# A change to a kernel

A Trainium2 kernel in raw Bass for eight cores. Each change is traced through the code before it is run; then its result is given, and at the end why.

## The inputs

From the reference program:

~~~python
D_MODEL = 2048
BATCH = 4
SEQ = 2048
DEPTH = 1
N_META = 16
S5_WIDTH = 1024
S5_GROUP = 16
S5_GROUPS = S5_WIDTH // S5_GROUP
S5_STATE = 64
N_DIR = 2
CONV_WIDTH = 1024
CONV_K = 3
FFN_HIDDEN = ((math.ceil(8 * D_MODEL / 3) + 255) // 256) * 256
IN_COLS = S5_WIDTH + 3 * CONV_WIDTH + 2 * D_MODEL
RMS_EPS = 1e-6
DT_MIN = 1e-3
DT_MAX = 1e-1
LAM_RE_MAX = -1e-4
kernel_name = 'hybrid_s5_shortconv_gated_encoder_block'
def setup_inputs(seed: int = 0) -> dict:
    key = jax.random.key(seed)
    ks = jax.random.split(key, 32)
    f32 = jnp.float32
    G, P, Q = S5_GROUPS, S5_STATE, S5_GROUP
    def nrm(k, shape, scale):
        return jax.random.normal(k, shape, f32) * scale
    x = nrm(ks[0], (BATCH, SEQ, D_MODEL), 1.0)
    meta = nrm(ks[1], (N_META, D_MODEL), 1.0)
    g_mix_pre = 1.0 + nrm(ks[2], (DEPTH, D_MODEL), 0.02)
    g_mix_post = 1.0 + nrm(ks[3], (DEPTH, D_MODEL), 0.02)
    g_ffn_pre = 1.0 + nrm(ks[4], (DEPTH, D_MODEL), 0.02)
    g_ffn_post = 1.0 + nrm(ks[5], (DEPTH, D_MODEL), 0.02)
    w_in = nrm(ks[6], (DEPTH, D_MODEL, IN_COLS), D_MODEL ** -0.5)
    gate_b = nrm(ks[7], (DEPTH, 2 * D_MODEL), 0.01)
    n_idx = jnp.arange(P, dtype=f32)
    lam_re = -0.5 + nrm(ks[8], (DEPTH, N_DIR, G, P), 0.01)
    lam_im = math.pi * n_idx + nrm(ks[9], (DEPTH, N_DIR, G, P), 0.01)
    log_dt = jax.random.uniform(ks[10], (DEPTH, N_DIR, G), f32,
                                math.log(DT_MIN), math.log(DT_MAX))
    b_re = nrm(ks[11], (DEPTH, N_DIR, G, P, Q), (2.0 * Q) ** -0.5)
    b_im = nrm(ks[12], (DEPTH, N_DIR, G, P, Q), (2.0 * Q) ** -0.5)
    c_re = nrm(ks[13], (DEPTH, N_DIR, G, Q, P), (2.0 * P) ** -0.5)
    c_im = nrm(ks[14], (DEPTH, N_DIR, G, Q, P), (2.0 * P) ** -0.5)
    d_skip = nrm(ks[15], (DEPTH, S5_WIDTH), 1.0)
    w_glu = nrm(ks[16], (DEPTH, S5_WIDTH, S5_WIDTH), S5_WIDTH ** -0.5)
    b_glu = nrm(ks[17], (DEPTH, S5_WIDTH), 0.01)
    w_s_up = nrm(ks[18], (DEPTH, S5_WIDTH, D_MODEL), S5_WIDTH ** -0.5)
    conv_w = nrm(ks[19], (DEPTH, CONV_K, CONV_WIDTH), CONV_K ** -0.5)
    conv_b = nrm(ks[20], (DEPTH, CONV_WIDTH), 0.01)
    w_c_up = nrm(ks[21], (DEPTH, CONV_WIDTH, D_MODEL), CONV_WIDTH ** -0.5)
    w_o = nrm(ks[22], (DEPTH, D_MODEL, D_MODEL), D_MODEL ** -0.5)
    w_ffn_in = nrm(ks[23], (DEPTH, D_MODEL, 2 * FFN_HIDDEN), D_MODEL ** -0.5)
    w_ffn_out = nrm(ks[24], (DEPTH, FFN_HIDDEN, D_MODEL), FFN_HIDDEN ** -0.5)
    return {'x': x, 'meta': meta, 'g_mix_pre': g_mix_pre, 'g_mix_post': g_mix_post,
            'g_ffn_pre': g_ffn_pre, 'g_ffn_post': g_ffn_post, 'w_in': w_in, 'gate_b': gate_b,
            'lam_re': lam_re, 'lam_im': lam_im, 'log_dt': log_dt, 'b_re': b_re, 'b_im': b_im,
            'c_re': c_re, 'c_im': c_im, 'd_skip': d_skip, 'w_glu': w_glu, 'b_glu': b_glu,
            'w_s_up': w_s_up, 'conv_w': conv_w, 'conv_b': conv_b, 'w_c_up': w_c_up,
            'w_o': w_o, 'w_ffn_in': w_ffn_in, 'w_ffn_out': w_ffn_out}
~~~

## The kernel

This version passes the check below. Parts that the changes do not touch are left out, as marked.

~~~python
import math
from contextlib import ExitStack
import numpy as np
import ml_dtypes
import concourse.bass as bass
import concourse.mybir as mybir
from concourse.ap import AP
from concourse.bass_utils import run_bass_kernel_spmd
F32 = mybir.dt.float32
BF16 = mybir.dt.bfloat16
I32 = mybir.dt.int32
ALU = mybir.AluOpType
AF = mybir.ActivationFunctionType
D = 2048
NTOK = 1024
NROW = 2080
NCH = 260
FFN = 5632
NFC = FFN // 128
TWO_PI = 2.0 * math.pi
SIN_S = 1.0 - 1e-5
MAGIC = 1.5 * 2.0 ** 23
NCORES = 8
LO = 16512
HI = 229376
NPOS = (130, 258)
HELD = (0, 2, 4)
LATE = (6, 8, 12, 14)
EARLY = (1, 3, 5, 7, 9, 10, 11, 13, 15)
TABLE_SET = {AF.Sqrt: "sqrt", AF.Exp: "exp", AF.Gelu_apprx_tanh: "gelu", AF.Sin: "silu", AF.Tanh: "silu", AF.Silu: "silu"}
def mk(v, dims, off=0):
    return AP(v.tensor, v.offset + off, [list(v.ap[0])] + [list(d) for d in dims])
class Op:
    def __init__(self, idx, eng, fns, cost, deps, prio, dma, slot, table, lag):
        self.idx, self.eng, self.fns, self.cost, self.deps = idx, eng, fns, cost, deps
        self.prio, self.dma, self.slot, self.table, self.lag = prio, dma, slot, table, lag
        self.is_output = False
class Sched:
    ENG = ("pe", "act", "dve", "pool", "sp")
    DMA_RATE = 330e3
    PIECE = 8
    BASE = {"A": 0, "S": 100000, "M": 300000}
    BASE_D = {"pe": 200000, "act": 50000, "dve": 50000, "pool": 50000, "sp": 50000}
    def __init__(self, nc, stack):
        self.nc, self.stack = nc, stack
        self.eng = {"pe": nc.tensor, "act": nc.scalar, "dve": nc.vector, "pool": nc.gpsimd, "sp": nc.sync}
        self.ops = []
        self.last_w, self.readers, self.seen = {}, {}, set()
        self.inherit, self.touch, self.tiles = {}, {}, []
        self.stream = "A"
        self.sub = None
    def tile(self, name, shape, dtype, addr):
        nbytes = int(np.prod(shape[1:])) * (2 if dtype == BF16 else 4)
        lo, hi = addr, addr + nbytes
        assert LO + hi <= HI, ("SBUF overflow", name, hi)
        assert name not in self.touch, name
        self.inherit[name] = [n for (n, a, b) in self.tiles if a < hi and lo < b]
        self.touch[name] = set()
        self.tiles.append((name, lo, hi))
        return self.nc.alloc_sbuf_tensor_at(name, list(shape), dtype, offset=LO + addr)
    def add(self, eng, fns, cost, reads, writes, dma=None, slot=None, table=None, lag=0.0, early=0):
        idx = len(self.ops)
        deps = set()
        for k in list(reads) + list(writes):
            tn = k[0] if isinstance(k, tuple) else k
            if k not in self.seen:
                self.seen.add(k)
                for n in self.inherit.get(tn, ()):
                    deps |= self.touch[n]
            if tn in self.touch:
                self.touch[tn].add(idx)
        for k in reads:
            if k in self.last_w:
                deps.add(self.last_w[k])
            if isinstance(k, tuple) and k[0] == "ps":
                for r in self.readers.get(k, ()):
                    if self.ops[r].eng != eng:
                        deps.add(r)
        for k in writes:
            rd = self.readers.get(k, ())
            deps.update(rd)
            if k in self.last_w and not rd:
                deps.add(self.last_w[k])
        for k in reads:
            self.readers.setdefault(k, []).append(idx)
        for k in writes:
            self.last_w[k] = idx
            self.readers[k] = []
        base = self.BASE_D[eng] if self.stream == "D" else self.BASE[self.stream]
        if eng == "pe" and self.stream == "S":
            base = -50000
        prio = ((base + self.sub if self.sub is not None else base) - early, idx)
        self.ops.append(Op(idx, eng, fns, cost, deps, prio, dma, slot, table, lag))
        return self.ops[-1]
    def order(self):
        n = len(self.ops)
        users = [[] for _ in range(n)]
        left = [0] * n
        for o in self.ops:
            left[o.idx] = len(o.deps)
            for d in o.deps:
                users[d].append(o.idx)
        ready = {e: [] for e in self.ENG}
        at = [0.0] * n
        end = [0.0] * n
        for o in self.ops:
            if left[o.idx] == 0:
                ready[o.eng].append(o.idx)
        free = {e: 0.0 for e in self.ENG}
        dma_free = 0.0
        table = None
        out = []
        self.start_at = at
        while len(out) < n:
            best = None
            for e in self.ENG:
                if not ready[e]:
                    continue
                t = max(free[e], min(at[i] for i in ready[e]))
                i = min((i for i in ready[e] if at[i] <= t + 0.09), key=lambda i: self.ops[i].prio)
                t = max(t, at[i])
                if best is None or t < best[0]:
                    best = (t, i, e)
            t, i, e = best
# ... lines 125 to 130 left out
            free[e] = t + cost
            if o.dma is not None:
                s = max(t + cost, dma_free)
                dma_free = s + o.dma / self.DMA_RATE
# ... lines 135 to 137 left out
            at[i] = t
            out.append(i)
            for u in users[i]:
                left[u] -= 1
                lat = 0.25 if self.ops[u].eng != e else 0.0 if e == "pe" else 0.08
                at[u] = max(at[u], end[i] + lat + self.ops[u].lag)
                if left[u] == 0:
                    ready[self.ops[u].eng].append(u)
        self.model_end = max(end)
        return out
    def emit(self):
        seq = self.order()
        sem = {e: self.stack.enter_context(self.nc.semaphore("s_" + e)) for e in self.ENG}
# ... lines 151 to 154 left out
        def wait(e, src, val):
            if src == e and e == "pe":
                return
            if src not in cnt:
                val = dcnt[src]
            if known[e].get(src, 0) >= val:
                return
            known[e][src] = val
            self.eng[e].wait_ge(sem[src] if src in cnt else dsem[src], val)
        for i in seq:
# ... lines 165 to 172 left out
            if o.dma is not None:
                if o.slot not in dsem:
                    dsem[o.slot] = self.stack.enter_context(self.nc.semaphore("d_" + o.slot))
                    dcnt[o.slot] = 0
                dcnt[o.slot] += 16
                o.fns[0](self.eng[o.eng]).then_inc(dsem[o.slot], 16)
                where[i] = (o.slot, dcnt[o.slot])
            else:
                for f in o.fns:
                    ins = f(self.eng[o.eng])
                cnt[o.eng] += 1
                ins.then_inc(sem[o.eng], 1)
                where[i] = (o.eng, cnt[o.eng])
        for o in self.ops:
            if o.is_output:
                wait("sp", o.slot, 16)
        self.n_sems = len(dsem) + len(cnt)
    def dma(self, q, out, in_, nbytes, slot, reads=(), writes=(), is_output=False, lag=0.0):
        o = self.add(q, [lambda e: e.dma_start(out=out, in_=in_)], 1.0 if q == "pool" else 0.4, reads, writes, dma=nbytes, slot=slot, lag=lag)
        o.is_output = is_output
    def mms(self, items, reads, writes, lag=0.0):
        def one(o, l, r, st, sp):
            return lambda e: e.matmul(o, lhsT=l, rhs=r, start=st, stop=sp)
        n = self.PIECE if self.stream == "D" else len(items)
        for i in range(0, len(items), n):
            part = items[i:i + n]
            self.add("pe", [one(*it[:5]) for it in part], sum(max(0.025, it[5] / 2400.0 + 0.0025) for it in part), reads, writes, lag=lag)
    def transposes(self, items, reads, writes, early=100000):
        def one(o, i, idn):
            return lambda e: e.transpose(out=o, in_=i, identity=idn)
        self.add("pe", [one(*it) for it in items], 0.08 * len(items), reads, writes, early=early)
    def act(self, out, in_, func, n, reads, writes, bias=0.0, scale=1.0, accum=None):
        ap = (not isinstance(bias, float)) + (not isinstance(scale, float))
        cost = 0.19 + 0.09 * ap + n / 1200.0 + (0.19 if accum is not None else 0.0)
        kw = {} if accum is None else {"accum_out": accum}
        if func == AF.Copy and isinstance(scale, float) and scale == 1.0:
            fn = lambda e: e.copy(out=out, in_=in_)
        elif isinstance(bias, float) and bias == 0.0:
            fn = lambda e: e.activation(out=out, in_=in_, func=func, scale=scale, **kw)
        else:
            fn = lambda e: e.activation(out=out, in_=in_, func=func, bias=bias, scale=scale, **kw)
        self.add("act", [fn], cost, reads, writes, table=TABLE_SET.get(func))
    def tt(self, out, a, b, op, n, reads, writes, f=1.0):
        self.add("dve", [lambda e: e.tensor_tensor(out=out, in0=a, in1=b, op=op)], (n * f + 151) / 960.0, reads, writes)
    def stt(self, out, in0, scalar, in1, op0, op1, n, reads, writes):
        self.add("dve", [lambda e: e.scalar_tensor_tensor(out=out, in0=in0, scalar=scalar, in1=in1, op0=op0, op1=op1)],
                 (n + 151) / 960.0, reads, writes)
    def ts(self, out, in0, s1, s2, op0, op1, n, reads, writes, f=0.5):
        if s2 is None:
            fn = lambda e: e.tensor_scalar(out=out, in0=in0, scalar1=s1, scalar2=None, op0=op0)
        else:
            fn = lambda e: e.tensor_scalar(out=out, in0=in0, scalar1=s1, scalar2=s2, op0=op0, op1=op1)
        self.add("dve", [fn], (n * f + 151) / 960.0, reads, writes)
    def scan(self, out, d0, d1, n, reads, writes):
        self.add("dve", [lambda e: e.tensor_tensor_scan(out=out, data0=d0, data1=d1, initial=0.0, op0=ALU.mult, op1=ALU.add)],
                 (2 * n + 151) / 960.0, reads, writes)
    def copy(self, out, in_, n, reads, writes, f=1.0):
        self.add("dve", [lambda e: e.tensor_copy(out=out, in_=in_)], (n * f + 151) / 960.0, reads, writes)
    def memset(self, out, val, reads, writes):
        self.add("dve", [lambda e: e.memset(out, val)], 0.07, reads, writes)
    def fill(self, out, val, reads, writes):
        self.add("pool", [lambda e: e.memset(out, val)], 0.15, reads, writes)
    def recip(self, out, in_, reads, writes):
        self.add("dve", [lambda e: e.reciprocal(out=out, in_=in_)], 0.17, reads, writes)
    def rsum(self, out, in_, reads, writes):
        self.add("dve", [lambda e: e.tensor_reduce(out=out, in_=in_, axis=mybir.AxisListType.X, op=ALU.add)], 0.17, reads, writes)
def build_nc():
    nc = bass.Bass("TRN2", target_bir_lowering=False)
    with ExitStack() as stack:
        S = Sched(nc, stack)
        _program(nc, S)
        S.emit()
    print("model", round(S.model_end, 1), "us,", S.n_sems, "semaphores")
    return nc
def _program(nc, S):
    def din(name, shape, dt=F32):
        return nc.dram_tensor(name, list(shape), dt, kind="ExternalInput").ap()
    def scratch(name, shape, dt):
        return nc.dram_tensor(name, list(shape), dt, kind="Internal").ap()
    xseq = din("xseq", [NROW, D])
    lam_d = din("lam", [128, 192])
    pB_d = din("pB", [8, 128, 512])
# ... lines 255 to 258 left out
    gains_d = din("gains", [4, 128, D])
# ... lines 260 to 266 left out
    out_d = nc.dram_tensor("out", [NTOK, D], F32, kind="ExternalOutput").ap()
# ... lines 268 to 270 left out
    gs_d = scratch("gs_d", [16, 128, NTOK], F32)
    hs_d = scratch("hs_d", [NTOK, D], F32)
    ps = [nc.alloc_psum_tensor("ps%d" % i, [128, 512], F32) for i in range(8)]
    pools = {"s": [0, 1, 2, 3], "a": [4, 5], "t": [6, 7], "d": [4, 5, 6, 7], "all": list(range(8))}
    rr = {"s": 0, "a": 0, "t": 0, "d": 0, "all": 0}
    def bank(p):
        i = pools[p][rr[p] % len(pools[p])]
        rr[p] += 1
        return ps[i], ("ps", i)
    def flat(ap):
        n = len(ap.ap) - 1
        names = "abcdef"[:n]
        return ap.rearrange("p " + " ".join(names) + " -> p (" + " ".join(names) + ")")
    cb = S.tile("cb", [128, 464], BF16, 0)
    kpos = S.tile("kpos", [128, 260], F32, 928)
    vecs = S.tile("vecs", [128, 136], F32, 1984)
    hb = S.tile("hb", [128, 40], F32, 2528)
    small = S.tile("small", [128, 64], F32, 2688)
# ... lines 289 to 292 left out
    V_GB, V_BGLU, V_CW, V_CB, V_DSK = 0, 32, 40, 64, 72
    hT = S.tile("hT", [128, 16, 1026], BF16, 3072)
    XIN = [S.tile("xin%d" % i, [128, D], F32, a) for i, a in enumerate((35904, 44096, 52288, 197248))]
    xslot = lambda i: i if i < 4 else (i - 4) % 3
    gpre = S.tile("gpre", [128, D], F32, 60480)
    XS = [S.tile("xs%d" % i, [128, D], BF16, 68672 + 4096 * i) for i in range(2)]
    slot_of = lambda i: (0, 1, 4, 5)[i % 4] if i < 9 else i % 2 if i < 14 else i % 4
    wus = S.tile("wus", [128, 8, 16, 128], BF16, 76864)
    XSE = [S.tile("xs%d" % (4 + i), [128, D], BF16, 109632 + 4096 * i) for i in range(2)]
    XS = dict(enumerate(XS + [None, None] + XSE))
    hTf = S.tile("hTf", [128, 16, 512], BF16, 109632)
    ubuf = S.tile("ubuf", [128, 8, 8, 130], BF16, 126016)
    uedge = S.tile("uedge", [128, 8, 32], BF16, 142656)
    hTe = S.tile("hTe", [128, 16, 32], BF16, 143168)
    tiles = [("own", t) for t in range(6)] + [("edge", 0)] + [("own", t) for t in range(6, 8)] + [("far", t) for t in range(8)]
    def load_x(i):
        kind, t = tiles[i]
        xb, key = XIN[xslot(i)], ("xin%d" % xslot(i),)
        slot = "xin%d" % xslot(i)
        if kind == "edge":
            S.dma("sp", xb[0:16, :], xseq[0:16, :], 131072, slot, writes=[key + (0,)])
            S.dma("sp", xb[16:32, :], xseq[NROW - 16:NROW, :], 131072, slot, writes=[key + (1,)])
        else:
            r0 = 16 + 128 * t + (1024 if kind == "far" else 0)
            for h in range(2 if i == 3 else 1):
                c = slice(1024 * h, 1024 * h + 1024) if i == 3 else slice(0, D)
                S.dma("sp", xb[:, c], xseq[r0:r0 + 128, c], 524288 if i == 3 else 1048576, slot + "h" * h, writes=[key + (h,)] if i == 3 else [key + (0,), key + (1,)])
    g96 = S.tile("g96", [128, 128], F32, 208320)
    gpt = S.tile("gpt", [128, 128], BF16, 208832)
    expo = S.tile("expo", [128, 18 * 64], F32, 159808)
    lam = S.tile("lam_s", [128, 192], F32, 207552)
# ... lines 324 to 330 left out
    GP = [("gpt", q) for q in range(3)]
# ... lines 332 to 343 left out
    GPRE = [("gpre", w) for w in range(4)]
# ... lines 345 to 349 left out
    def norm(i):
        kind, t = tiles[i]
        P = 32 if kind == "edge" else 128
        xb, xk = XIN[xslot(i)], [("xin%d" % xslot(i), 0), ("xin%d" % xslot(i), 1)]
# ... lines 354 to 362 left out
        S.act(sc, sc, AF.Sqrt, 1, [ck], [ck], bias=1e-6, scale=1.0 / D)
# ... lines 364 to 396 left out
    def uproj(src, keys, j0, nj, far):
        off = 0 if far else 2
        for m in range(8):
            pb, pk = bank("a")
            w = 128 * nj
            S.mms([(pb[:, 0:w], wus[:, m, k, :], src[:, k, :], k == 0, k == 15, w) for k in range(16)],
                  [("wus", m)] + keys, [pk])
            S.act(ubuf[:, m, j0:j0 + nj, off:off + 128], pb[:, 0:w].rearrange("p (j n) -> p j n", j=nj), AF.Copy, w,
                  [pk], [("ubuf", m, j0 // 2 + q) for q in range(nj // 2)])
            if j0 + nj == 8:
                uout(m, far)
    def uout(m, far):
        S.dma("act", u_d[far, m], flat(ubuf[:, m, :, :]), 266240, "uo%d%d" % (far, m), reads=[("ubuf", m, q) for q in range(5)],
              writes=[("u_d", m, far)])
    def uedge_copy(far):
        src = mk(uedge[:], [[32, 8], [1, 8], [8, 2]], off=16 * far)
        dst = mk(ubuf[:], [[1040, 8], [130, 8], [1, 2]], off=128 * far)
        S.copy(dst, src, 128, ["uedge"], [("ubuf", m, 4) for m in range(8)])
# ... lines 415 to 440 left out
    S.stream = "S"
    for (dst, src, n, name) in ((lam, lam_d, 98304, "lam_s"), (vecs, vecs_d, 69632, "vecs"), (kpos, cf_d, 133120, "kpos")):
        S.dma("sp", dst[:], src, n, name, reads=[("small", 5)], writes=[name])
    tbK = S.tile("tbK", [128, 2, 18 * 64], F32, 146496)
    wtab = S.tile("wtab", [128, 2, 8 * 64], F32, 155712)
    sm = S.tile("sm", [128, 12, 64], F32, 208320)
    TT = [S.tile("tt%d" % i, [128, 18 * 64], F32, 172672 + 4608 * i) for i in range(6)]
    qi = S.tile("qi", [128, 18 * 64], I32, 172672 + 4608 * 6)
# ... lines 449 to 452 left out
    LRE, LIM, LDT = lam[:, 0:64], lam[:, 64:128], lam[:, 128:192]
    (s_lr, s_dt, s_ldt, s_th, s_zr, s_zi, s_den, s_t1, s_t2, s_t3, s_rho, s_phi) = range(12)
    def sv(i):
        return sm[:, i, :]
    def sk(i):
        return ("sm", i)
    NT = 18 * 64
    def range_reduce(r, x, q, n, keys):
        rk, xk, qk = keys
        S.ts(q, x, 1.0 / TWO_PI, None, ALU.mult, None, n, [xk], [qk])
        S.stt(r, q, -TWO_PI, x, ALU.mult, ALU.add, n, [qk, xk], [rk])
# ... lines 464 to 470 left out
    K_ = ["tt%d" % i for i in range(6)]
# ... lines 472 to 475 left out
    S.act(SS, T1, AF.Sin, NT, [K_[4]], [K_[2]], scale=SIN_S)
    S.act(T2, T1, AF.Abs, NT, [K_[4]], [K_[5]])
    S.act(CC, T2, AF.Sin, NT, [K_[5], ("small", 63)], [K_[3]], bias=halfpi, scale=-SIN_S)
    ARE, AIM = tbK[:, 0, :], tbK[:, 1, :]
# ... lines 480 to 500 left out
    WR, WI = wtab[:, 0, :], wtab[:, 1, :]
# ... lines 502 to 507 left out
    ASUM, WSUM = ARE[:, 512:1024], AIM[:, 512:1024]
# ... lines 509 to 515 left out
    S.stream = "A"
    for i in range(2, 4):
        XS[i] = S.tile("xs%d" % i, [128, D], BF16, 189056 + 4096 * i)
    for i in range(7, len(tiles)):
        stage_a(i)
    S.stream = "S"
    PT = S.tile("ptmp", [128, 2, 1024], F32, 159808)
    Wt = S.tile("Wt", [128, 2, 8, 128], BF16, 168000)
    M1 = [S.tile("M1_%d" % i, [128, 2, 8, 128], BF16, 172672 + 4096 * i) for i in range(2)]
    Mst = [S.tile("Mst%d" % i, [128, 2, 2, 4, 128], BF16, 180864 + 4096 * i) for i in range(2)]
    Vst = [S.tile("Vst%d" % i, [128, 2, 2, 4, 128], BF16, 189056 + 4096 * i) for i in range(2)]
    tA = S.tile("trA", [128, 1032], F32, 197248)
    tB = S.tile("trB", [128, 1032], F32, 201376)
    bsum = S.tile("bsum", [128, 2, 128], F32, 211392)
    PB = [S.tile("pB0", [128, 4, 128], F32, 205504), S.tile("pB1", [128, 4, 128], F32, 144192)]
    def prep1(b):
        p = b % 2
        pB, pk = PB[p], "pB%d" % p
# ... lines 534 to 542 left out
        BR, BI, CR, CI = range(4)
# ... lines 544 to 548 left out
        cs = lambda i: mk(bsum[:, i, :], [[16, 8], [0, 8], [1, 16]])
# ... lines 550 to 559 left out
    def prep2(b):
        p = b % 2
        WK = [("Wt", 0), ("Wt", 1)]
        MK = [("M1_%d" % p, 0), ("M1_%d" % p, 1)]
# ... lines 564 to 591 left out
    UB = [S.tile("Ub%d" % i, [128, 8, NCH], BF16, 57408 + 4160 * i) for i in range(2)]
    Xt = S.tile("Xt", [128, 2064], F32, 82112)
    Pt = S.tile("Pt", [128, 2064], F32, 82112 + 8256)
    Qt = S.tile("Qt", [128, 2064], F32, 82112 + 16512)
    CO = [S.tile("CO0", [128, 520], F32, 106880), S.tile("CO1", [128, 1032], F32, 108960)]
    SN = [S.tile("SN0", [128, 1040], F32, 113088), S.tile("SN1", [128, 2064], F32, 117248)]
    RH = [S.tile("RH0", [128, 520], F32, 125504), S.tile("RH1", [128, 1032], F32, 127584)]
    Gt = S.tile("Gt", [128, 2, 2, 4, 128], BF16, 131712)
    yt = S.tile("yt", [128, 8, 128], F32, 135808)
    GO = [S.tile("go%d" % i, [128, 8, 128], BF16, 139904 + 2048 * i) for i in range(2)]
    def load_u(b):
        ub = UB[b % 2]
        for far in range(2):
            for j in range(8):
                src = u_d[far, b].rearrange("(g c) (j n) -> j c g n", g=8, j=8)[j]
                S.dma("sp", ub[16 * j:16 * j + 16, :, 130 * far:130 * far + 130], src, 33280, "ub%d%d" % (far, b % 2), reads=[("u_d", b, far)],
                      writes=[("Ub%d" % (b % 2), j, far)])
    def ukeys(b):
        return [("Ub%d" % (b % 2), j, far) for j in range(8) for far in range(2)]
    def trig(b, d):
        NP = NPOS[d]
        W = 4 * NP
# ... lines 614 to 616 left out
        TK = [("trA", gq) for gq in range(4)]
# ... lines 618 to 626 left out
    def scan_stage(b, d):
        p = b % 2
        NP = NPOS[d]
        W = 4 * NP
# ... lines 631 to 643 left out
        XK = [("Xt", ri, gq) for ri in range(2) for gq in range(4)]
        PK = [("Pt", 0), ("Pt", 1)]
        SK = [("SN%d" % d, 0), ("SN%d" % d, 1)]
# ... lines 647 to 655 left out
        cs = mk(CO[d][:], [[0, 2], [NP, 4], [1, 128]], off=k0)
# ... lines 657 to 692 left out
    S.sub = 0
    prep1(0)
    prep2(0)
    S.sub = 9
# ... lines 697 to 700 left out
        S.sub = 10 * (b + 1)
# ... lines 702 to 712 left out
    S.sub = None
    S.stream = "D"
    WR_ = [S.tile("wr%d" % i, [128, 16, 128], BF16, 35904 + 4096 * i) for i in range(3)]
    xcs = S.tile("xcs", [128, 1280], F32, 48192)
    vv = S.tile("vv", [128, NTOK], F32, 53312)
    cv = S.tile("cv", [128, 8, NTOK], BF16, 65728)
    ring = [0]
    def wload(src, k=16):
        i = ring[0] % 3
        ring[0] += 1
        S.dma("pool", flat(WR_[i][:, 0:k, :]), src, k * 65536, "wr%d" % i, writes=[("wr%d" % i,)])
        return WR_[i], ("wr%d" % i,)
    HT = [("hT", t, h) for t in range(8) for h in range(2)]
    HALO = [("hT", 8), ("hT", 9)]
    S3 = [(0, 342), (342, 684), (684, 1026)]
    def xmap(lo, hi):
        if hi <= 1024:
            return [(lo, hi)]
        return [(lo, 1024), (1024, 1026)]
    for j in range(8):
# ... lines 733 to 746 left out
        ZK = [("xcs", lo, a) for (lo, hi) in S3 for (a, z) in xmap(lo, hi)]
        S.act(xcs[:, 1:128], xcs[:, 1024:1151], AF.Copy, 127, ZK, [("xcs", "lo")])
        S.act(xcs[:, 1152:1279], xcs[:, 129:256], AF.Copy, 127, ZK, [("xcs", "hi")])
        ZK += [("xcs", "lo"), ("xcs", "hi")]
        w0, w1, w2 = [vecs[:, V_CW + 8 * q + j:V_CW + 8 * q + j + 1] for q in range(3)]
        cbias = vecs[:, V_CB + j:V_CB + j + 1]
        wb, wk = wload(w_in[16 + j])
        S.act(vv[:], xcs[:, 128:1152], AF.Identity, NTOK, ZK + ["vecs"], ["vv"], bias=cbias, scale=w1)
        S.stt(vv[:], xcs[:, 0:1024], w0, vv[:], ALU.mult, ALU.add, NTOK, ZK + ["vv", "vecs"], ["vv"])
        S.stt(vv[:], xcs[:, 256:1280], w2, vv[:], ALU.mult, ALU.add, NTOK, ZK + ["vv", "vecs"], ["vv"])
        for blk in range(2):
            cs = slice(512 * blk, 512 * blk + 512)
            pb, pk = bank("d")
            S.mms([(pb[:, 0:512], wb[:, k, :], hT[:, k, cs], k == 0, k == 15, 512) for k in range(16)], [wk] + HT, [pk])
            S.tt(cv[:, j, cs], pb[:], vv[:, cs], ALU.mult, 512, [pk, "vv"], [("cv", j, blk)])
    CV = [[("cv", j, blk) for j in range(8)] for blk in range(2)]
    TC = [S.tile("tc%d" % i, [128, 512], F32, 48192 + 2048 * i) for i in range(2)]
    YS = [S.tile("ys%d" % i, [128, 512], F32, 52352 + 2048 * i) for i in range(2)]
    KEEP = list(zip(TC + YS, ("tc0", "tc1", "ys0", "ys1")))
    for m in range(16):
        wc, wck = wload(w_c_up[m], 8)
        wg, wgk = wload(w_in[48 + m])
        for blk in range(2):
            cs = slice(512 * blk, 512 * blk + 512)
            pc, pck = bank("d")
            S.mms([(pc[:], wc[:, k, :], cv[:, k, cs], k == 0, k == 7, 512) for k in range(8)], [wck] + CV[blk], [pck])
            pg, pgk = bank("d")
            S.mms([(pg[:], wg[:, k, :], hT[:, k, cs], k == 0, k == 15, 512) for k in range(16)], [wgk] + HT, [pgk])
            kt, kk = KEEP[(2 * m + blk) % 4]
            S.act(kt[:], pg[:], AF.Tanh, 512, [pgk, "hb"], [kk], bias=hb[:, 16 + m:17 + m], scale=0.5)
            S.stt(kt[:], kt[:], 1.0, pc[:], ALU.add, ALU.mult, 512, [kk, pck], [kk])
            S.dma("sp", yc_d[m][:, cs], kt[:], 262144, kk, reads=[kk], writes=[("yc_d", m, blk)], lag=2.0)
    for e, m in enumerate(EARLY):
        wg, wgk = wload(w_in[32 + m])
        for blk in range(2):
            cs = slice(512 * blk, 512 * blk + 512)
            pg, pgk = bank("d")
            S.mms([(pg[:], wg[:, k, :], hT[:, k, cs], k == 0, k == 15, 512) for k in range(16)], [wgk] + HT, [pgk])
            kt, kk = KEEP[(2 * e + blk) % 4]
            S.act(kt[:], pg[:], AF.Tanh, 512, [pgk, "hb"], [kk], bias=hb[:, m:m + 1], scale=0.5)
            S.dma("sp", gs_d[m][:, cs], kt[:], 262144, kk, reads=[kk], writes=[("gs_d", m, blk)], lag=2.0)
    HOLD = [S.tile("hold%d" % i, [128, 512], F32, 65728 + 2048 * i if i < 4 else 207040 + 2048 * (i - 4)) for i in range(6)]
    for h, m in enumerate(HELD):
        wg, wgk = wload(w_in[32 + m])
        for blk in range(2):
            cs = slice(512 * blk, 512 * blk + 512)
            pg, pgk = bank("d")
            S.mms([(pg[:], wg[:, k, :], hT[:, k, cs], k == 0, k == 15, 512) for k in range(16)], [wgk] + HT, [pgk])
            S.act(HOLD[2 * h + blk][:], pg[:], AF.Tanh, 512, [pgk, "hb"], ["hold%d" % (2 * h + blk)], bias=hb[:, m:m + 1], scale=0.5)
    S.stream = "M"
    wgl = S.tile("wgl", [128, 8, 1024], BF16, 144000)
    for kq in range(4):
        S.dma("pool", flat(wgl[:, 2 * kq:2 * kq + 2, :]), w_glu[:, 2048 * kq:2048 * kq + 2048], 1048576, "wgl%d" % kq,
              reads=[("gs_d", EARLY[kq + 2], 0)], writes=[("wgl", kq)])
    gT = S.tile("gT", [128, 8, 8, 128], BF16, 160384)
    for b in range(8):
        for g8 in range(8):
            src = g_d[b].rearrange("(i c) (g n) -> g c i n", i=8, g=8)[g8]
            q = "sp" if b < 7 else ("sp", "act", "pool")[g8 % 3]
            S.dma(q, gT[16 * g8:16 * g8 + 16, b, :, :], src, 32768, "gT%d%s" % (b, q), reads=[("g_d", b)], writes=[("gT", b, g8)])
    GK = [("gT", b, g8) for b in range(8) for g8 in range(8)]
    g3 = S.tile("g3", [128, 8, NTOK], BF16, 180416)
    YR = [S.tile("yr%d" % i, [128, 512], F32, 196800 + 2048 * i) for i in range(5)]
    WS = [S.tile("ws%d" % i, [128, 8, 128], BF16, 35904 + 2048 * i) for i in range(5)]
    WG = [S.tile("wg%d" % i, [128, 16, 128], BF16, 46144 + 4096 * i) for i in range(2)]
    TS = [S.tile("tsm%d" % i, [128, 512], F32, 54336 + 2048 * i) for i in range(4)]
    mgd = S.tile("mgd", [128, 16, NTOK], BF16, 82112)
    GS = [S.tile("gs%d" % i, [128, NTOK], F32, 164032 + 4096 * i) for i in range(2)]
    gT2 = gT[:].rearrange("p b i n -> p b (i n)")
    WK = [("wgl", kq) for kq in range(4)]
    def glu(m, blk, pb, pk, ks):
        S.mms([(pb[:], wgl[:, k, 128 * m:128 * m + 128], gT2[:, k, 512 * blk:512 * blk + 512], k == 0, k == 7, 512) for k in ks],
              WK + [("gT", k, g8) for k in ks for g8 in range(8)], [pk])
    first = {}
    for q, i in enumerate((4, 5, 6, 7, 0, 1, 2, 3)):
        first[q] = (ps[i], ("ps", i))
        glu(q // 2, q % 2, *first[q], range(6))
    for m in range(8):
        for blk in range(2):
# ... lines 826 to 832 left out
            S.act(TS[ti][:], pb[:], AF.Tanh, 512, [pk, "hb"], ["tsm%d" % ti], bias=hb[:, 32 + m:33 + m], scale=0.5)
            S.stt(g3[:, m, 512 * blk:512 * blk + 512], TS[ti][:], 1.0, gT2[:, m, 512 * blk:512 * blk + 512], ALU.add, ALU.mult, 512,
                  ["tsm%d" % ti] + GK, [("g3", m, blk)])
    G3 = [("g3", m, blk) for m in range(8) for blk in range(2)]
    for m in range(16):
        wi, gi = m % 5, LATE.index(m) % 2 if m in LATE else 0
        late = [("gT", 7, g8) for g8 in range(8)]
        S.dma("pool", flat(WS[wi][:]), w_s_up[m], 524288, "ws%d" % wi, reads=late if 2 <= m < 5 else [], writes=["ws%d" % wi])
        if m in EARLY:
            ei = EARLY.index(m) % 2
            gs, gk = GS[ei], ("gs%d" % ei,)
            S.dma("sp", gs[:], gs_d[m], 524288, "gs%d" % ei, reads=[("gs_d", m, 0), ("gs_d", m, 1)], writes=[gk])
        elif m in LATE:
            S.dma("pool", flat(WG[gi][:]), w_in[32 + m], 1048576, "wg%d" % gi, reads=late if m in LATE[:2] else [], writes=["wg%d" % gi])
        for blk in range(2):
            yi = (2 * m + blk) % 5
            S.dma("sp", YR[yi][:], yc_d[m][:, 512 * blk:512 * blk + 512], 262144, "yr%d" % yi, reads=[("yc_d", m, blk)], writes=["yr%d" % yi])
        for blk in range(2):
            cs = slice(512 * blk, 512 * blk + 512)
            ti = (2 * m + blk) % 4
            t, tk = TS[ti], "tsm%d" % ti
            if m in EARLY:
                src, sk_ = gs[:, cs], gk
            elif m in HELD:
                hi = 2 * HELD.index(m) + blk
                src, sk_ = HOLD[hi][:], "hold%d" % hi
            else:
                pg, pgk = bank("all")
                S.mms([(pg[:], WG[gi][:, k, :], hT[:, k, cs], k == 0, k == 15, 512) for k in range(16)], ["wg%d" % gi] + HT, [pgk])
                S.act(t[:], pg[:], AF.Tanh, 512, [pgk, "hb"], [tk], bias=hb[:, m:m + 1], scale=0.5)
                src, sk_ = t[:], tk
            pc, pck = bank("all")
            S.mms([(pc[:], WS[wi][:, k, :], g3[:, k, cs], k == 0, k == 7, 512) for k in range(8)], ["ws%d" % wi] + G3, [pck])
            S.stt(t[:], src, 1.0, pc[:], ALU.add, ALU.mult, 512, [sk_, pck], [tk])
            yi = (2 * m + blk) % 5
            S.stt(mgd[:, m, cs], t[:], 0.5, YR[yi][:], ALU.mult, ALU.add, 512, [tk, "yr%d" % yi], [("mgd", m, blk)])
    at_wo = lambda q: (73920, 78016, 65728, 69824)[q] if q < 4 else 114880 + 4096 * (q - 4)
    WO = [S.tile("wo%d" % q, [128, 4, 512], BF16, at_wo(q)) for q in range(16)]
    for nb in range(4):
        for kq in range(4):
            q = 4 * nb + kq
            after = ([("gs_d", EARLY[-3 + min(kq, 1)], 1)], [("g3", kq, 0)], [("mgd", 12 + kq, 0)], [("mgd", 15, 1)])[nb]
            S.dma("pool", flat(WO[q][:]), w_o[nb][:, 2048 * kq:2048 * kq + 2048], 1048576, "wo%d" % q, reads=after, writes=["wo%d" % q])
    gpost = S.tile("gpost", [128, D], F32, 164032)
    gfpre = S.tile("gfpre", [128, D], F32, 172224)
    S.dma("sp", gpost[:], gains_d[1], 1048576, "gpost", writes=["gpost"])
    S.dma("sp", gfpre[:], gains_d[2], 1048576, "gfpre", reads=[("mgd", 15, 0)], writes=["gfpre"])
    OS = [S.tile("os%d" % i, [128, D], F32, a) for i, a in enumerate((180416, 188608, 56384, 35904, 44096))]
    xr = S.tile("xr", [128, D], F32, 196800)
    XG = [S.tile("xg%d" % i, [128, D], BF16, a) for i, a in enumerate((204992, 52288))]
    hN = S.tile("hN", [128, 16, NTOK], BF16, 3072)
    ssq = S.tile("ssq", [128, 48], F32, 209088)
    sg = S.tile("sg", [128, 32], F32, 209280)
    sqo = S.tile("sqo", [128, 512], BF16, 209408)
    def rnorm(dst, dk, src, srck, bias):
        S.act(dst, src, AF.Sqrt, 1, srck, [dk], bias=bias, scale=1.0 / D)
        S.recip(dst, dst, [dk], [dk])
    def project(t, nb):
        os_, ok = OS[t % 5], "os%d" % (t % 5)
        pb, pk = bank("all")
        S.mms([(pb[:], mgd[:, k, 128 * t:128 * t + 128], WO[4 * nb + k // 4][:, k % 4, :], k == 0, k == 15, 512) for k in range(16)],
              ["wo%d" % (4 * nb + kq) for kq in range(4)] + [("mgd", m, t // 4) for m in range(16)], [pk])
        S.act(sqo[:], pb[:], AF.Square, 512, [pk], ["sqo", ("ssq", t, nb)], accum=ssq[:, 4 * t + nb:4 * t + nb + 1])
        S.tt(os_[:, 512 * nb:512 * nb + 512], pb[:], gpost[:, 512 * nb:512 * nb + 512], ALU.mult, 512, [pk, "gpost"], [(ok, nb)])
    def load_r(t):
        for h in range(2):
            hc = slice(1024 * h, 1024 * h + 1024)
            S.dma("sp", xr[:, hc], xseq[16 + 128 * t:144 + 128 * t, hc], 524288, "xr%d" % h, writes=[("xr", h)])
    load_r(0)
    def finish(t):
        os_, ok = OS[t % 5], "os%d" % (t % 5)
        xg, xk = XG[(t + 1) % 2], "xg%d" % ((t + 1) % 2)
        OK = [(ok, nb) for nb in range(4)]
        r1, r1k = sg[:, 2 * t:2 * t + 1], ("sg", 2 * t)
        r2, r2k = sg[:, 2 * t + 1:2 * t + 2], ("sg", 2 * t + 1)
        S.rsum(r1, ssq[:, 4 * t:4 * t + 4], [("ssq", t, nb) for nb in range(4)], [r1k])
        rnorm(r1, r1k, r1, [r1k], 4e-6)
        for h in range(2):
            hc = slice(1024 * h, 1024 * h + 1024)
            S.stt(os_[:, hc], os_[:, hc], r1, xr[:, hc], ALU.mult, ALU.add, 1024, OK[2 * h:2 * h + 2] + [r1k, ("xr", h)], OK[2 * h:2 * h + 2])
        if t + 1 < 8:
            load_r(t + 1)
        S.dma("sp", hs_d[128 * t:128 * t + 128, :], os_[:], 1048576, ok, reads=OK, writes=[("hs_d", t)])
        S.act(xg[:], os_[:], AF.Square, D, OK, [xk, r2k], accum=r2)
        rnorm(r2, r2k, r2, [r2k], 1e-6)
        S.stt(xg[:], os_[:], r2, gfpre[:], ALU.mult, ALU.mult, D, OK + [r2k, "gfpre"], [xk])
        for h in range(2):
            pb, pk = bank("all")
            pv = pb[:].bitcast(BF16)
            S.transposes([(pv[:, k * 128:(k + 1) * 128], xg[:, (8 * h + k) * 128:(8 * h + k + 1) * 128], identb) for k in range(8)],
                         [xk, "cb"], [pk], early=0)
            src = pv.rearrange("p (a b) -> p a b", a=8)
            dst = hN[:, 8 * h:8 * h + 8, 128 * t:128 * t + 128]
            if h == 0:
                S.act(dst, src, AF.Copy, 1024, [pk], [("hN", t, h)])
            else:
                S.copy(dst, src, 1024, [pk], [("hN", t, h)], f=0.5)
    for nb in range(4):
        for t in range(5):
            project(t, nb)
    for t in range(8):
        if t >= 3 and t + 2 < 8:
            for nb in range(4):
                project(t + 2, nb)
        finish(t)
    WF = [S.tile("wf%d" % i, [128, 16, 128], BF16, 35904 + 4096 * i) for i in range(5)]
    SG = [S.tile("sgt%d" % i, [128, 512], F32, 56384 + 2048 * i) for i in range(4)]
    agr = S.tile("agr", [128, NFC, NTOK], BF16, 64576)
    fr = [0]
    def fload(src):
        i = fr[0] % 5
        fr[0] += 1
        S.dma("pool", flat(WF[i][:]), src, 1048576, "wf%d" % i, writes=[("wf%d" % i,)])
        return WF[i], ("wf%d" % i,)
    HN = [[("hN", t, h) for t in range(4 * blk, 4 * blk + 4) for h in range(2)] for blk in range(2)]
    for mi in range(NFC):
        wg, wgk = fload(w_fi[mi])
        wu, wuk = fload(w_fi[NFC + mi])
        for blk in range(2):
            cs = slice(512 * blk, 512 * blk + 512)
            pg, pgk = bank("all")
            S.mms([(pg[:], wg[:, k, :], hN[:, k, cs], k == 0, k == 15, 512) for k in range(16)], [wgk] + HN[blk], [pgk])
            pu, puk = bank("all")
            S.mms([(pu[:], wu[:, k, :], hN[:, k, cs], k == 0, k == 15, 512) for k in range(16)], [wuk] + HN[blk], [puk])
            ti = (2 * mi + blk) % 4
            S.act(SG[ti][:], pg[:], AF.Silu, 512, [pgk], ["sgt%d" % ti])
            S.tt(agr[:, mi, cs], pu[:], SG[ti][:], ALU.mult, 512, [puk, "sgt%d" % ti], [("agr", mi, blk)])
    WFO = [S.tile("wfo%d" % i, [128, 11, 512], BF16, 154688 + 11264 * i) for i in range(4)]
    gp2a = S.tile("gp2a", [128, 1536], F32, 199744)
    gp2b = S.tile("gp2b", [128, 512], F32, 205888)
    S.dma("sp", gp2a[:], gains_d[3][:, 0:1536], 786432, "gp2a", writes=["gp2a"])
    S.dma("sp", gp2b[:], gains_d[3][:, 1536:2048], 262144, "gp2b", writes=["gp2b"])
    facc = S.tile("facc", [128, 8, 1536], F32, 3072)
    HSA = [S.tile("hsa0", [128, 1536], F32, 52224), None]
    HSB = [S.tile("hsb0", [128, 512], F32, 58368), S.tile("hsb1", [128, 512], F32, 209280)]
    STG = [S.tile("stg%d" % i, [128, 512], F32, 60416 + 2048 * i) for i in range(2)]
    fs = S.tile("fs", [128, 48], F32, 208000)
    sqj = S.tile("sqj", [128, 512], BF16, 208256)
    def evac(t, nb, pb, pk):
        S.act(sqj[:], pb[:], AF.Square, 512, [pk], ["sqj", ("fs", t, nb)], accum=fs[:, 4 * t + nb:4 * t + nb + 1])
        if nb < 3:
            S.tt(facc[:, t, 512 * nb:512 * nb + 512], pb[:], gp2a[:, 512 * nb:512 * nb + 512], ALU.mult, 512, [pk, "gp2a"], [("facc", t, nb)])
        else:
            S.tt(STG[t % 2][:], pb[:], gp2b[:], ALU.mult, 512, [pk, "gp2b"], ["stg%d" % (t % 2)])
    def fomm(t, kc, pb, pk):
        S.mms([(pb[:], agr[:, 11 * kc + k, 128 * t:128 * t + 128], WFO[kc][:, k, :], kc == 0 and k == 0, kc == 3 and k == 10, 512)
               for k in range(11)], [("wfo%d" % kc,)] + [("agr", 11 * kc + k, t // 4) for k in range(11)], [pk])
    for nb in range(4):
        for kc in range(4):
            S.dma("pool", flat(WFO[kc][:]), w_fo[4 * kc + nb], 11 * 262144, "wfo%d" % kc,
                  reads=[("agr", 14 + 6 * kc, 0)] if nb == 0 else [], writes=[("wfo%d" % kc,)])
            if nb == 3:
                continue
            if kc == 0:
                bs = [(ps[t], ("ps", t)) for t in range(8)]
            for t in range(8):
                fomm(t, kc, *bs[t])
                if kc == 3:
                    evac(t, nb, *bs[t])
    HSA[1] = S.tile("hsa1", [128, 1536], F32, 199744)
    def load_h(t):
        i = t % 2
        S.dma("sp", HSA[i][:], hs_d[128 * t:128 * t + 128, 0:1536], 786432, "hsa%d" % i, reads=[("hs_d", t)], writes=["hsa%d" % i])
        S.dma("sp", HSB[i][:], hs_d[128 * t:128 * t + 128, 1536:2048], 262144, "hsb%d" % i, reads=[("hs_d", t)], writes=["hsb%d" % i])
    load_h(0)
    load_h(1)
    for t in range(8):
        i = t % 2
        pb, pk = ps[t], ("ps", t)
# ... lines 1002 to 1004 left out
        r, rk = fs[:, 32 + t:33 + t], ("fs", 32 + t)
        S.rsum(r, fs[:, 4 * t:4 * t + 4], [("fs", t, nb) for nb in range(4)], [rk])
        rnorm(r, rk, r, [rk], 1e-6)
        rows = slice(128 * t, 128 * t + 128)
        for c in range(3 if t == 7 else 1):
            lo, hi = (512 * c, 512 * c + 512) if t == 7 else (0, 1536)
            FK = [("facc", t, nb) for nb in range(lo // 512, hi // 512)]
# ... lines 1012 to 1018 left out
def _consts():
    r = np.arange(128)
    ii, jj = r[:, None] // 16, r[None, :] // 16
    cb = np.zeros((128, 464), np.float32)
    cb[:, 0:128] = np.eye(128)
    for p in (0, 64, 96):
        cb[p:p + 16, 128:144] = np.eye(16)
    cb[:, 144:208] = np.concatenate([np.eye(64), np.eye(64)], 0)
    cb[:, 208:336] = (jj >= ii)
    cb[:, 336:464] = (ii >= jj)
    cf = np.arange(NCH, dtype=np.float32)
    return np.ascontiguousarray(np.broadcast_to(cf[None, :], (128, NCH))), cb.astype(ml_dtypes.bfloat16)
def _blocks(w, n):
    k, c = w.shape[0] // 128, w.shape[1] // n
    return np.ascontiguousarray(np.asarray(w).reshape(k, 128, c, n).transpose(2, 1, 0, 3)).reshape(c, 128, k * n)
def _core_inputs(inp, b, half, shared):
# ... lines 1035 to 1039 left out
        xseq = np.concatenate([meta, perm(x[:1024]), perm(x[1024:]), z16], 0)
        od = (0, 1)
    else:
        xseq = np.concatenate([z16, perm(x[1024:][::-1]), perm(x[:1024][::-1]), meta[::-1]], 0)
# ... lines 1044 to 1046 left out
    src = [np.asarray(inp[k])[0] for k in ("lam_re", "lam_im", "log_dt", "b_re", "b_im", "c_re", "c_im")]
# ... lines 1048 to 1059 left out
    def fm(v):
        return np.asarray(v, np.float32).reshape(-1, 128).T
# ... lines 1062 to 1070 left out
    vecs[:, 72:136] = np.tile(np.asarray(inp["d_skip"][0]).reshape(64, 16).T, (8, 1))
# ... lines 1072 to 1074 left out
_NC_CACHE = {}
# ... lines 1076 to 1104 left out
~~~

## The check

Each version is built for the chip and then run in the instruction-level simulator with its race detector on. The run must end, and the outputs must be finite and agree with the reference within bounds. A version can fail by a data race, a semaphore race, a deadlock, NaN or inf, wrong values, a read of memory that it has not written, or a refusal by the build. The simulator fills memory that was never written with NaN and refuses most reads of bytes that still belong to an earlier tile.

## Change 1, to the kernel above

~~~diff
--- before.py
+++ after.py
@@ -24,6 +24,7 @@
 LO = 16512
 HI = 229376
 NPOS = (130, 258)
+FLIPPED = 8
 HELD = (0, 2, 4)
 LATE = (6, 8, 12, 14)
 EARLY = (1, 3, 5, 7, 9, 10, 11, 13, 15)
@@ -49,14 +50,20 @@
         self.inherit, self.touch, self.tiles = {}, {}, []
         self.stream = "A"
         self.sub = None
-    def tile(self, name, shape, dtype, addr):
+    def region(self, name, lo, hi):
+        self.inherit[name] = [n for (n, a, b) in self.tiles if a < hi and lo < b]
+        self.touch[name] = set()
+        self.tiles.append((name, lo, hi))
+    def tile(self, name, shape, dtype, addr, parts=None):
         nbytes = int(np.prod(shape[1:])) * (2 if dtype == BF16 else 4)
         lo, hi = addr, addr + nbytes
         assert LO + hi <= HI, ("SBUF overflow", name, hi)
         assert name not in self.touch, name
-        self.inherit[name] = [n for (n, a, b) in self.tiles if a < hi and lo < b]
-        self.touch[name] = set()
-        self.tiles.append((name, lo, hi))
+        if parts is None:
+            self.region(name, lo, hi)
+        else:
+            for i in range(parts[1]):
+                self.region("%s%d" % (parts[0], i), lo + i * nbytes // parts[1], lo + (i + 1) * nbytes // parts[1])
         return self.nc.alloc_sbuf_tensor_at(name, list(shape), dtype, offset=LO + addr)
     def add(self, eng, fns, cost, reads, writes, dma=None, slot=None, table=None, lag=0.0, early=0):
         idx = len(self.ops)
@@ -190,6 +197,8 @@
     def dma(self, q, out, in_, nbytes, slot, reads=(), writes=(), is_output=False, lag=0.0):
         o = self.add(q, [lambda e: e.dma_start(out=out, in_=in_)], 1.0 if q == "pool" else 0.4, reads, writes, dma=nbytes, slot=slot, lag=lag)
         o.is_output = is_output
+    def flip(self, out, in_, nbytes, slot, reads, writes):
+        self.add("sp", [lambda e: e.dma_start(out=out, in_=in_, transpose=True)], 0.4, reads, writes, dma=1.5 * nbytes, slot=slot)
     def mms(self, items, reads, writes, lag=0.0):
         def one(o, l, r, st, sp):
             return lambda e: e.matmul(o, lhsT=l, rhs=r, start=st, stop=sp)
@@ -810,7 +819,7 @@
     WS = [S.tile("ws%d" % i, [128, 8, 128], BF16, 35904 + 2048 * i) for i in range(5)]
     WG = [S.tile("wg%d" % i, [128, 16, 128], BF16, 46144 + 4096 * i) for i in range(2)]
     TS = [S.tile("tsm%d" % i, [128, 512], F32, 54336 + 2048 * i) for i in range(4)]
-    mgd = S.tile("mgd", [128, 16, NTOK], BF16, 82112)
+    mgd = S.tile("mgd", [128, 8, 16, 128], BF16, 82112, parts=("mg", 8))
     GS = [S.tile("gs%d" % i, [128, NTOK], F32, 164032 + 4096 * i) for i in range(2)]
     gT2 = gT[:].rearrange("p b i n -> p b (i n)")
     WK = [("wgl", kq) for kq in range(4)]
@@ -865,21 +874,23 @@
             S.mms([(pc[:], WS[wi][:, k, :], g3[:, k, cs], k == 0, k == 7, 512) for k in range(8)], ["ws%d" % wi] + G3, [pck])
             S.stt(t[:], src, 1.0, pc[:], ALU.add, ALU.mult, 512, [sk_, pck], [tk])
             yi = (2 * m + blk) % 5
-            S.stt(mgd[:, m, cs], t[:], 0.5, YR[yi][:], ALU.mult, ALU.add, 512, [tk, "yr%d" % yi], [("mgd", m, blk)])
+            four = lambda v: v.rearrange("p (a n) -> p a n", a=4)
+            S.stt(mgd[:, 4 * blk:4 * blk + 4, m, :], four(t[:]), 0.5, four(YR[yi][:]), ALU.mult, ALU.add, 512, [tk, "yr%d" % yi],
+                  [("mg%d" % (4 * blk + i), m) for i in range(4)])
     at_wo = lambda q: (73920, 78016, 65728, 69824)[q] if q < 4 else 114880 + 4096 * (q - 4)
     WO = [S.tile("wo%d" % q, [128, 4, 512], BF16, at_wo(q)) for q in range(16)]
     for nb in range(4):
         for kq in range(4):
             q = 4 * nb + kq
-            after = ([("gs_d", EARLY[-3 + min(kq, 1)], 1)], [("g3", kq, 0)], [("mgd", 12 + kq, 0)], [("mgd", 15, 1)])[nb]
+            after = ([("gs_d", EARLY[-3 + min(kq, 1)], 1)], [("g3", kq, 0)], [("mg0", 12 + kq)], [("mg4", 15)])[nb]
             S.dma("pool", flat(WO[q][:]), w_o[nb][:, 2048 * kq:2048 * kq + 2048], 1048576, "wo%d" % q, reads=after, writes=["wo%d" % q])
     gpost = S.tile("gpost", [128, D], F32, 164032)
     gfpre = S.tile("gfpre", [128, D], F32, 172224)
     S.dma("sp", gpost[:], gains_d[1], 1048576, "gpost", writes=["gpost"])
-    S.dma("sp", gfpre[:], gains_d[2], 1048576, "gfpre", reads=[("mgd", 15, 0)], writes=["gfpre"])
+    S.dma("sp", gfpre[:], gains_d[2], 1048576, "gfpre", reads=[("mg0", 15)], writes=["gfpre"])
     OS = [S.tile("os%d" % i, [128, D], F32, a) for i, a in enumerate((180416, 188608, 56384, 35904, 44096))]
-    xr = S.tile("xr", [128, D], F32, 196800)
-    XG = [S.tile("xg%d" % i, [128, D], BF16, a) for i, a in enumerate((204992, 52288))]
+    XR = [S.tile("xr%d" % i, [128, D], F32, a) for i, a in enumerate((196800, 82112))]
+    XG = [S.tile("xg%d" % i, [128, D], BF16, a) for i, a in enumerate((204992, 52288, 98496))]
     hN = S.tile("hN", [128, 16, NTOK], BF16, 3072)
     ssq = S.tile("ssq", [128, 48], F32, 209088)
     sg = S.tile("sg", [128, 32], F32, 209280)
@@ -888,20 +899,24 @@
         S.act(dst, src, AF.Sqrt, 1, srck, [dk], bias=bias, scale=1.0 / D)
         S.recip(dst, dst, [dk], [dk])
     def project(t, nb):
-        os_, ok = OS[t % 5], "os%d" % (t % 5)
+        oi = 3 if t == 7 else t % 5
+        os_, ok = OS[oi], "os%d" % oi
         pb, pk = bank("all")
-        S.mms([(pb[:], mgd[:, k, 128 * t:128 * t + 128], WO[4 * nb + k // 4][:, k % 4, :], k == 0, k == 15, 512) for k in range(16)],
-              ["wo%d" % (4 * nb + kq) for kq in range(4)] + [("mgd", m, t // 4) for m in range(16)], [pk])
+        S.mms([(pb[:], mgd[:, t, k, :], WO[4 * nb + k // 4][:, k % 4, :], k == 0, k == 15, 512) for k in range(16)],
+              ["wo%d" % (4 * nb + kq) for kq in range(4)] + [("mg%d" % t, m) for m in range(16)], [pk])
         S.act(sqo[:], pb[:], AF.Square, 512, [pk], ["sqo", ("ssq", t, nb)], accum=ssq[:, 4 * t + nb:4 * t + nb + 1])
         S.tt(os_[:, 512 * nb:512 * nb + 512], pb[:], gpost[:, 512 * nb:512 * nb + 512], ALU.mult, 512, [pk, "gpost"], [(ok, nb)])
     def load_r(t):
         for h in range(2):
             hc = slice(1024 * h, 1024 * h + 1024)
-            S.dma("sp", xr[:, hc], xseq[16 + 128 * t:144 + 128 * t, hc], 524288, "xr%d" % h, writes=[("xr", h)])
+            S.dma("sp", XR[t % 2][:, hc], xseq[16 + 128 * t:144 + 128 * t, hc], 524288, "xr%d%d" % (t % 2, h), writes=[("xr%d" % (t % 2), h)])
     load_r(0)
+    load_r(1)
     def finish(t):
-        os_, ok = OS[t % 5], "os%d" % (t % 5)
-        xg, xk = XG[(t + 1) % 2], "xg%d" % ((t + 1) % 2)
+        oi = 3 if t == 7 else t % 5
+        os_, ok = OS[oi], "os%d" % oi
+        xi = (1, 0, 1, 0, 2, 1, 0, 2)[t]
+        xg, xk = XG[xi], "xg%d" % xi
         OK = [(ok, nb) for nb in range(4)]
         r1, r1k = sg[:, 2 * t:2 * t + 1], ("sg", 2 * t)
         r2, r2k = sg[:, 2 * t + 1:2 * t + 2], ("sg", 2 * t + 1)
@@ -909,13 +924,16 @@
         rnorm(r1, r1k, r1, [r1k], 4e-6)
         for h in range(2):
             hc = slice(1024 * h, 1024 * h + 1024)
-            S.stt(os_[:, hc], os_[:, hc], r1, xr[:, hc], ALU.mult, ALU.add, 1024, OK[2 * h:2 * h + 2] + [r1k, ("xr", h)], OK[2 * h:2 * h + 2])
-        if t + 1 < 8:
-            load_r(t + 1)
+            S.stt(os_[:, hc], os_[:, hc], r1, XR[t % 2][:, hc], ALU.mult, ALU.add, 1024, OK[2 * h:2 * h + 2] + [r1k, ("xr%d" % (t % 2), h)], OK[2 * h:2 * h + 2])
+        if t + 2 < 8:
+            load_r(t + 2)
         S.dma("sp", hs_d[128 * t:128 * t + 128, :], os_[:], 1048576, ok, reads=OK, writes=[("hs_d", t)])
         S.act(xg[:], os_[:], AF.Square, D, OK, [xk, r2k], accum=r2)
         rnorm(r2, r2k, r2, [r2k], 1e-6)
         S.stt(xg[:], os_[:], r2, gfpre[:], ALU.mult, ALU.mult, D, OK + [r2k, "gfpre"], [xk])
+        if t < FLIPPED:
+            S.flip(hN[:, :, 128 * t:128 * t + 128], xg[:], 524288, xk, [xk], [("hN", t, 0), ("hN", t, 1)])
+            return
         for h in range(2):
             pb, pk = bank("all")
             pv = pb[:].bitcast(BF16)
@@ -935,14 +953,15 @@
             for nb in range(4):
                 project(t + 2, nb)
         finish(t)
-    WF = [S.tile("wf%d" % i, [128, 16, 128], BF16, 35904 + 4096 * i) for i in range(5)]
+    WF = [S.tile("wf%d" % i, [128, 16, 128], BF16, a) for i, a in enumerate((52288, 35904, 40000, 44096, 48192, 90304, 94400, 164032, 168128))]
     SG = [S.tile("sgt%d" % i, [128, 512], F32, 56384 + 2048 * i) for i in range(4)]
     agr = S.tile("agr", [128, NFC, NTOK], BF16, 64576)
     fr = [0]
     def fload(src):
-        i = fr[0] % 5
+        n = fr[0]
+        i = (5, 6, 3, 4, 7, 8)[n] if n < 6 else (n - 6) % 5
         fr[0] += 1
-        S.dma("pool", flat(WF[i][:]), src, 1048576, "wf%d" % i, writes=[("wf%d" % i,)])
+        S.dma("pool", flat(WF[i][:]), src, 1048576, "wf%d" % i, reads=[("hN", 2, 0)] if n < 6 else [], writes=[("wf%d" % i,)])
         return WF[i], ("wf%d" % i,)
     HN = [[("hN", t, h) for t in range(4 * blk, 4 * blk + 4) for h in range(2)] for blk in range(2)]
     for mi in range(NFC):
~~~

### Trace

**Step 1. The hunks, in order.**
- `FLIPPED = 8`: a constant compared with `t` in `finish`.
- `region` and `tile(..., parts=)`: one allocation may now carry several dependency regions, each with its own `inherit` and `touch`.
- `flip`: an SP DMA with `transpose=True`, on a slot semaphore.
- `mgd`: shape becomes [128, 8, 16, 128], 32768 bytes at 82112, regions `mg0`..`mg7`.
- The merge `S.stt`: output is four token tiles of row `m`, under four keys.
- The `after` list and `gfpre`: their keys move to `mg0` and `mg4`.
- `XR`: two buffers, at 196800 and 82112. `XG`: a third buffer at 98496.
- `project`: reads `mgd[:, t, k, :]` under `("mg%d" % t, m)`; `os` index is 3 for t = 7.
- `load_r`: uses `XR[t % 2]`; a second call `load_r(1)` stands before `finish`; later calls become `load_r(t + 2)`.
- `finish`: new `xi` table, and the flip replaces the PE transposes.
- `WF`: nine buffers; `fload` uses 5, 6, 3, 4, 7, 8 first, then 0..4 in turn.

**Step 2. Region arithmetic.** `nbytes` is 8·16·128·2 = 32768, and each part is 4096 bytes. So `mg0` is 82112–86208, `mg1` to 90304, `mg2` to 94400, `mg3` to 98496, `mg4` to 102592, and `mg7` ends at 114880. Element `[t, k, n]` lies at 4096·t + 256·k + 2·n, which is inside region t. Region names and tensor slices agree.

**Step 3. The merge write.** Does each token land where `project` reads it? For blk 1, `mgd[:, 4:8, m, :]` is [128, 4, 128], and `four(t[:])` splits 512 columns into 4 by 128. Column 512 + 128·i + n goes to tile 4 + i, position n. Keys `mg4`..`mg7` are written, and `project` reads all 16 of `("mg%d" % t, m)`. All 16 are written under those names first. The operands are SBUF operands of VectorE with dim 0 as the partition; this closes.

**Step 4. The moved gates.** `("mg0", 12 + kq)` and `("mg4", 15)` are written by the merge of m = 12..15, ahead in program order. These DMAs also enter `touch["mg0"]` and `touch["mg4"]`, which matters for later tiles on the same bytes.

**Step 5. The new `xr1` buffer, first trip.** `XR[1]` covers 82112 to 82112 + 8192 = 90304, exactly `mg0` and `mg1`. `tile` gives `inherit["xr1"]` the names `mg0` and `mg1`, among older ones. The dependency is collected only when a key is first seen:

`if k not in self.seen:` ... `for n in self.inherit.get(tn, ()): deps |= self.touch[n]`

That takes the contents of `touch` at that moment. When is `("xr1", 0)` first seen? The lines are `load_r(0)` and `load_r(1)`, followed by `def finish(t):`. The first `project` call is below: `for nb in range(4): for t in range(5): project(t, nb)`. So `load_r(1)` is added before any `project`. At that moment `touch["mg0"]` holds the sixteen blk 0 merge writes, the WO loads q = 8..11 and the `gfpre` load; `touch["mg1"]` holds the merge writes. No matmul of `project(0, nb)` or `project(1, nb)` is in either set.

**Step 6. Does the other side supply the edge?** `project(0, 0)` reads `("mg0", m)`. Those keys are already in `seen`, and `last_w` for them is the merge `stt`. The load wrote `("xr1", h)`, a different key. The matmul therefore depends on the merge, the WO pieces and its PSUM bank, and not on the load. The load depends on the merge and a few DMAs. Neither direction has an edge.

**Step 7. Could an incidental wait order them?** The load's own SP waits are for VectorE merges and the DMA slots of WO 8..11 and `gfpre`. None of these follows a `project` matmul: WO 8..11 wait on merges, by `after`. Apart from the waits for the output DMAs at its end, `wait` in `emit` adds waits only for dependencies; part of `emit` is left out, but `order` uses the same `deps`. The SP work that follows `project`, such as `hs_d` for t = 0, needs `finish(0)` and hence `project(0, 0..3)`; it has a larger index in the same stream, so it does not precede an already ready load by priority.

In time, the load becomes ready after WO 8..11 arrive, 4 MiB or about 13 µs at `DMA_RATE`. `project` for nb = 0 spends five tiles of 16 matmuls at about 0.216 µs, roughly 17 µs, and `project(0, 1)`, `(0, 2)`, `(0, 3)` come later still. The write of fp32 rows of `xseq` thus falls before or among reads of `mgd[:, 0]` and `mgd[:, 1]`. Engines run in parallel and are ordered only by semaphores, as the Trainium skill's architecture page states. Nothing orders this pair.

**Step 8. Other trips of `load_r`.** `load_r(2)` in `finish(0)` writes `("xr0", h)`, whose reader is the two `stt` of `finish(0)`. `load_r(3)` follows the `stt` of `finish(1)` in the same way. The fault belongs to the first `xr1` load, h = 0 over `mg0` and h = 1 over `mg1`.

**Step 9. `xg2` at 98496.** It overlays `mg4` and is first seen in `finish(4)`. All of `project(4, nb)` was added in the first double loop, so `touch["mg4"]` holds those matmuls. This one is ordered.

**Step 10. `os` and `XG` choice.** `project(7, nb)` is added at t = 5, after `finish(3)`; the write of `os3` gets the readers of t = 3, among them the `hs_d` DMA. `xi` runs 1, 0, 1, 0, 2, 1, 0, 2; each reuse writes key `xk`, whose readers include the preceding flip, so the wait is for the slot's full count.

**Step 11. `WF`.** `wf5` and `wf6` overlay `mg2`, `mg3`; `wf7` and `wf8` overlay `gpost`. Their first load comes after every `project` in program order, so `touch` is complete. `agr` rows 12 to 16 share bytes with `wf5`, `wf6`, but those keys are first seen after mi = 0's matmuls are in `touch`. Indices 5..8 are used only for n < 6. Clean.

**Step 12. The flip.** bf16, 128 partitions, SBUF destination, SP issue: within the DMA page's table of constraints. Transposes come from one queue in the printed lines, so the two-stream warning is not met. Whether the builder takes a [128, 2048] source against a [128, 16, 128] destination is not stated in the Trainium skill; it stays open.

**Step 13. Weighing.** The certain fault on the printed lines is the unordered DMA write of `xr1` over `mg0` and `mg1`, against TensorE reads in `project(0, nb)` and `project(1, nb)`. Corrupted values would follow, but the missing order is what a race detector meets first. The flip's acceptance is a lesser, open risk. The forecast is a data race.

Verdict before the run: it fails with a data race (chance of passing: 4 in 100).

### Result

The version failed with a data race.

~~~text
RaceCondition: Single-core race (core 0)
WRITE(xr1_169) without proper synchronization with prior op READ(mgd_142) which is PE instruction #4897, but this WRITE is only synchronized with PE instructions through #4896. The current op is SDMA packets on HWDGE queue of SP (qSPDynamicHW) engines 0,1,2,3,4,5,6,7,8,9,10,11,12,13,14,15 (#322 on engine 0).
Prior Instruction I-8864 :  PE Matmult out=[dt.float32@ps0_set:[[512, 128], [1, 512]]] in=[dt.bfloat16@wo0_145_set:[[2048, 128], [1, 512]], dt.bfloat16@mgd_142_set:[[16384, 128], [1, 128]]] start_tensor_calc=True stop_tensor_calc=False tile_size=(128, 128) tile_position=(0, 0) 
Current Instruction I-8971 :  SP DMACopy out=[dt.float32@xr1_169_set:[[2048, 128], [1, 1024]]] in=[dt.float32@xseq_set+294912:[[2048, 128], [1, 1024]]] queue=qSPDynamicHW mode=Copy oob_is_err=True cce_op=AluOpType.bypass single_packet=False ant_dge_precooked=True  update:S[d_xr10]+=16
~~~

## Trying a fix

Step 5 found it. `READ(mgd_142)` by PE #4897 is the first `project(0, 0)` matmul; offset 294912 is 144 * 2048, the h = 0 load of `load_r(1)`. A repair must make `("xr1", h)` first seen after every `project` of tiles 0 and 1.

~~~diff
--- before.py
+++ after.py
@@ -912,5 +912,4 @@
             S.dma("sp", XR[t % 2][:, hc], xseq[16 + 128 * t:144 + 128 * t, hc], 524288, "xr%d%d" % (t % 2, h), writes=[("xr%d" % (t % 2), h)])
     load_r(0)
-    load_r(1)
     def finish(t):
         oi = 3 if t == 7 else t % 5
@@ -949,4 +948,5 @@
         for t in range(5):
             project(t, nb)
+    load_r(1)
     for t in range(8):
         if t >= 3 and t + 2 < 8:
~~~

After the double loop, `touch["mg0"]` and `touch["mg1"]` hold all eight matmul groups of tiles 0 and 1, so both `xr1` loads wait for them. `finish(1)` still follows the load, and no space or semaphore is added. `xg2`, `wf5` and `wf6` are first seen late enough. The build evidently accepted the flip, but its block order and its run in the simulator remain unproved; that is the main risk. Chance of passing: 82 in 100.

The patched version passed the check.

The run confirms the order that the late first sight of `("xr1", h)` supplies, and the shapes of `flip` pass; the patched version was not run on a chip. The patch cures the fault. It gives up the overlap of the tile 1 row load with the `project` matmuls of tiles 0 and 1. "A repair must make" is too strong: an `xr1` placed off the bytes of `mg0` and `mg1` would also remove the conflict.

## Why change 1 failed

The rule is in `add`: inherited accessors are collected once, when a key is first seen, so accesses to the old tile that are added later get no edge to the new one. The Trainium skill's architecture page says engines synchronize only through semaphores. A chip would be exposed too: fp32 rows of `xseq` can replace `mgd` before the matmuls read it (not run). In the earlier kernel the single `xr` lay at 196800, outside `mgd`.

The trace in hindsight. The forecast was right, and steps 5 to 7 decided it. The figures recount: 4 MiB at `DMA_RATE` is 12.7 µs, and 80 matmuls at 0.216 µs are 17.3 µs.

Step 7 rests partly on left-out lines of `emit` and `order`; the message confirms its conclusion. Its list of what the load waits for is too short: `inherit["xr1"]` also names older tiles on those bytes, such as `wus` and `Xt`, and `wus` was read by TensorE matmuls. All those accesses come before `project`, so they give no order against its matmuls. Step 12's doubt, whether the builder takes the flip's shapes, is settled for build and simulator by the patched version, which keeps the flip.

To carry over. When a new buffer reuses the bytes of a live tile and dependencies are snapshotted at a key's first use, check that its first access is added after every access to the old tile on the shared bytes, readers as well as writers, or that another dependency orders the two.
